# A change to a kernel

A Trainium2 kernel in raw Bass. Each change is traced through the code before it is run; then its result is given, and at the end why.

## The inputs

From the reference program:

~~~python
D_MODEL = 2048
BATCH = 1
SEQ = 512
DEPTH = 2
DEC_BATCH = 8
DEC_SEQ = 1
PAST_LEN = 4096
PAGE_SIZE = 128
HEAD_DIM = 128
H_HG = 4
H_ML = 6
H_RT = 6
W_HG = H_HG * HEAD_DIM
W_ML = H_ML * HEAD_DIM
W_RT = H_RT * HEAD_DIM
D_MIX = W_HG + W_ML + W_RT
CONV_W = 4
HG_CHUNK = 16
CHUNK = 64
ROPE_BASE = 10000.0
EPS = 1e-6
COL_SIZES = (W_HG, W_HG, W_HG,
             W_ML, W_ML, W_ML, H_ML, H_ML,
             W_RT, W_RT, W_RT,
             D_MIX)
N_IN = sum(COL_SIZES)
kernel_name = 'hymba_hgrn2_mlstm_retnet_step'
_drawn_inputs = setup_inputs
def setup_inputs(seed: int = 0) -> dict:
    key = jax.random.key(seed)
    ks = jax.random.split(key, 24)
    def nrm(k, shape, s):
        return s * jax.random.normal(k, shape, dtype=jnp.float32)
    return {
        'x_prompt': nrm(ks[0], (BATCH, SEQ, D_MODEL), 1.0),
        'x_sample': nrm(ks[1], (DEC_BATCH, DEC_SEQ, D_MODEL), 1.0),
        'state_hgrn': nrm(ks[2], (DEPTH, DEC_BATCH, H_HG, HEAD_DIM, HEAD_DIM), 0.5),
        'state_mlstm_C': nrm(ks[3], (DEPTH, DEC_BATCH, H_ML, HEAD_DIM, HEAD_DIM), 0.5),
        'state_mlstm_n': nrm(ks[4], (DEPTH, DEC_BATCH, H_ML, HEAD_DIM), 0.5),
        'state_mlstm_m': nrm(ks[5], (DEPTH, DEC_BATCH, H_ML), 1.0),
        'state_mlstm_conv': nrm(ks[6], (DEPTH, DEC_BATCH, CONV_W - 1, 2 * W_ML), 1.0),
        'state_ret': nrm(ks[7], (DEPTH, DEC_BATCH, H_RT, HEAD_DIM, HEAD_DIM), 0.5),
        'c_prompt': nrm(ks[8], (BATCH, D_MODEL), 1.0),
        'c_sample': nrm(ks[9], (DEC_BATCH, D_MODEL), 1.0),
        'g_norm': 1.0 + nrm(ks[10], (DEPTH, D_MODEL), 0.02),
        'w_ada': nrm(ks[11], (DEPTH, D_MODEL, 3 * D_MODEL), 0.5 * D_MODEL ** -0.5),
        'b_ada': nrm(ks[12], (DEPTH, 3 * D_MODEL), 0.02),
        'w_in': nrm(ks[13], (DEPTH, D_MODEL, N_IN), D_MODEL ** -0.5),
        'hgrn_lb': nrm(ks[14], (DEPTH, W_HG), 1.0),
        'mlstm_conv_w': nrm(ks[15], (DEPTH, CONV_W, 2 * W_ML), CONV_W ** -0.5),
        'mlstm_conv_b': nrm(ks[16], (DEPTH, 2 * W_ML), 0.02),
        'mlstm_b_i': nrm(ks[17], (DEPTH, H_ML), 0.1),
        'mlstm_b_f': jnp.linspace(3.0, 6.0, H_ML, dtype=jnp.float32)[None, :] + nrm(ks[18], (DEPTH, H_ML), 0.1),
        'mlstm_skip': 1.0 + nrm(ks[19], (DEPTH, W_ML), 0.02),
        'w_gn': 1.0 + nrm(ks[20], (DEPTH, D_MIX), 0.02),
        'w_out': nrm(ks[21], (DEPTH, D_MIX, D_MODEL), D_MIX ** -0.5),
        'g_final': 1.0 + nrm(ks[22], (D_MODEL,), 0.02),
    }
def setup_inputs(seed=0):
    import zlib
    import numpy as np
    out = dict(_drawn_inputs(seed))
    spreads = {}
    factors = {'mlstm_skip': 8.0, 'w_gn': 8.0, 'g_final': 2.826}
    for name, (base, spread) in spreads.items():
        noise = np.random.default_rng([zlib.crc32(name.encode()), seed]).standard_normal(out[name].shape)
        drawn = base * np.exp(spread * noise) if base else spread * noise
        out[name] = __import__('jax').numpy.asarray(drawn.astype(out[name].dtype))
    for name, factor in factors.items():
        out[name] = (out[name] * factor).astype(out[name].dtype)
    return out
~~~

## The kernel

This version passes the check below. Parts that the changes do not touch are left out, as marked.

~~~python
from contextlib import ExitStack
import numpy as np
import concourse.bass as bass
from concourse import mybir
F32 = mybir.dt.float32
F32R = mybir.dt.float32r
U8 = mybir.dt.uint8
ALU = mybir.AluOpType
ACT = mybir.ActivationFunctionType
P = 128
DEPTH, D, T, NS, HD = 2, 2048, 512, 8, 128
KB = D // P
TOK = T + NS
HALF = TOK // 2
CH = 128
NC = T // CH
H_HG, H_ML, H_RT = 4, 6, 6
NH = H_HG + H_ML + H_RT
W_HG, W_ML, W_RT = H_HG * HD, H_ML * HD, H_RT * HD
COL_HG = (W_HG, 0, 2 * W_HG)
COL_ML = (3 * W_HG, 3 * W_HG + W_ML, 3 * W_HG + 2 * W_ML)
COL_GATES = 3 * W_HG + 3 * W_ML
COL_RT = tuple(COL_GATES + 2 * H_ML + j * W_RT for j in range(3))
COL_Z = COL_GATES + 2 * H_ML + 3 * W_RT
CONV_W = 4
PAD = CONV_W - 1
EPS = 1e-6
SCALE = HD ** -0.5
PAST = 4096
LEVELS = 7
ADA_N = 512
ADA_GROUPS = 2 * D // ADA_N
ADA_K = 2
ADA_PIECES = KB // ADA_K
ADA_SLOTS = 5
ADA_PAIRS = ADA_GROUPS * ADA_PIECES // 2
FIRST_PIECES = 32
SESSIONS = 32
RAW = 4
LOW_CUT = 4
LOW_FIRST = 4
TILES = 4 * NH + KB
R_GN, R_SKIP, R_CW = 0, NH, NH + H_ML
R_CB = R_CW + CONV_W * 2 * H_ML
R_NORM = R_CB + 2 * H_ML
R_LB = R_NORM + KB
N_PRM = R_LB + DEPTH * H_HG
N_BIAS = 3 * KB + KB
C_ID, C_NEG = 0, 128
C_SUM = 256
C_ONE = C_SUM + 9
C_PAIR = C_ONE + 128
N_CST = C_PAIR + 2
HC_D, HC_IN, HC_ST, HC_CD, HC_G = 0, 128, 640, 641, 645
N_HC = 653
GR = 98
KINDS = ["rt"] + ["hg"] * H_HG + ["ml"] * H_ML + ["rt"] * (H_RT - 1)
FIRST_ML = KINDS.index("ml")
BASE = {"hg": 0, "ml": H_HG, "rt": H_HG + H_ML}
COUNT = {"hg": H_HG, "ml": H_ML, "rt": H_RT}
COLS = {"hg": COL_HG, "ml": COL_ML, "rt": COL_RT}
STORES = {"hg": 2, "ml": 9, "rt": 2}
def stores_before(g):
    l, h = divmod(g, NH)
    per_layer = 3 + sum(STORES[k] for k in KINDS)
    return l * per_layer + 1 + sum(STORES[k] for k in KINDS[:h]) + (2 if h > FIRST_ML else 0)
# ... lines 67 to 99 left out
def program(nc, x_prompt, x_sample, st_hg, st_c, st_n, st_m, st_conv, st_rt, c_prompt, c_sample, g_norm,
# ... lines 101 to 103 left out
    with ExitStack() as ctx:
        def sb(name, *shape, dt=F32):
            return ctx.enter_context(nc.sbuf_tensor(name, list(shape), dt))
        def sem(name):
            return ctx.enter_context(nc.semaphore(name))
        pj = ctx.enter_context(nc.psum_tensor("pj", [P, 4, 512], F32))
        mx = ctx.enter_context(nc.psum_tensor("mx", [P, 4, 512], F32))
        cst = sb("cst", P, N_CST)
        lmask = sb("lmask", P, LEVELS * 128, dt=U8)
        with nc.sbuf_tensor("rows", [P, 2 * KB * TOK], F32) as rows_t:
# ... lines 114 to 118 left out
        with nc.sbuf_tensor("weight_pieces", [P, 4 * KB * P], F32) as pieces_t:
            pass
        whi = sb("whi", P, 2, KB * P, dt=F32R)
        wlo = sb("wlo", P, 2, KB * P, dt=F32R)
        xv = sb("xv", P, 2 * (PAD + TOK) + 3 * TOK)
        x0, x1 = xv[:, 0:PAD + TOK], xv[:, PAD + TOK:2 * (PAD + TOK)]
        v, q, k = (xv[:, 2 * PAD + m * TOK:2 * PAD + (m + 1) * TOK] for m in (2, 3, 4))
        t1, t2, t3, t4 = (sb(n, P, TOK) for n in ("t1", "t2", "t3", "t4"))
        with nc.sbuf_tensor("whi_third", [P, LEVELS * T], F32R) as third_t:
            pass
        whi_third = third_t[:, T * 2 + 384:T * 2 + 384 + KB * P]
        lev = sb("lev", P, LEVELS, T)
        qd, dt = sb("qd", P, T), sb("dt", P, T)
        z, zw = sb("z", P, TOK), sb("zw", P, TOK)
        a = t1[:, 0:T].rearrange("p (c t) -> p c t", c=NC)
        kt = t2[:, 0:T].rearrange("p (c t) -> p c t", c=NC)
        vt = v[:, 0:NC * (HD + 1)].rearrange("p (c t) -> p c t", c=NC)
        ho = k[:, 0:T].rearrange("p (c t) -> p c t", c=NC)
        st = sb("st", P, NC, HD + 1)
        ss2 = sb("ss", P, 2, NS, HD)
        ct = sb("ct", P, HD)
        big = lev[:, 4:6, :].rearrange("p a b -> p (a b)")
        r6, iw6 = (o[0:H_ML, n, 0:T] for n in (4, 5))
        levf = lev[:].rearrange("p a b -> p (a b)")
        q_pairs = levf[:, 0:2 * HD]
        rope_t = levf[:, 2 * HD:2 * HD + 2 * TOK]
        iw = levf[:, 2 * HD + 2 * TOK:2 * HD + 2 * TOK + T]
        hc2 = sb("hc", P, 2, N_HC)
        cvr = sb("cvr", NS * PAD, 2, HD)
        cvc = sb("cvc", P, 2, NS * PAD)
        cvo = sb("cvo", PAD + NS, 2, HD)
        nr2 = sb("nr", P, 2, HD)
        sr = sb("sr", P, 3, HD)
        sw = sb("sw", P, HD)
        sm = sb("sm", P, 64)
        bst = sb("bst", P, NC + 1, 6)
        bag = sb("bag", P, NC + 1, 2)
        rstd = sb("rstd", P, NC + 1)
        prm = sb("prm", P, N_PRM)
# ... lines 158 to 177 left out
        y_kept = nc.dram_tensor("y_kept", [DEPTH, P, KB * TOK], F32, kind="Internal").ap()
        rows_kept = nc.dram_tensor("rows_kept", [DEPTH, 2 * H_ML, T], F32, kind="Internal").ap()
        def y_tile(n):
            return (x0, x1)[n][:, 0:TOK] if n < 2 else (t1, t2, t3, t4)[n % 4][:]
# ... lines 182 to 202 left out
        z_quarter = sem("z_quarter")
        xt_ready, xt_taken = sem("xt_ready"), sem("xt_taken")
        silu_log, silu_sig, silu_exp = sem("silu_log"), sem("silu_sig"), sem("silu_exp")
        sct_made, sct_ready, sct_taken = sem("sct_made"), sem("sct_ready"), sem("sct_taken")
        init_done, lb_diff, lb_ln = sem("init_done"), sem("lb_diff"), sem("lb_ln")
        lb_log, lb_exp = sem("lb_log"), sem("lb_exp")
        prm_tr, prm_taken = sem("prm_tr"), sem("prm_taken")
        ada_taken, ada_sum = sem("ada_taken"), sem("ada_sum")
        ms_ready, rs_made = sem("ms_ready"), sem("rs_made")
        sq_acc, sq_sum = sem("sq_acc"), sem("sq_sum")
        h_hi, hn_ready, h_ready, hs_ready = sem("h_hi"), sem("hn_ready"), sem("h_ready"), sem("hs_ready")
        taken = sem("taken")
        out_added = sem("out_added")
        head_done = sem("head_done")
        ps = {n: sem("p_" + n) for n in ("score", "tr", "u", "o", "back", "cback",
                                         "conv", "ostr")}
        vs = {n: sem("v_" + n) for n in ("qk", "a", "chain", "ss", "ho", "blk", "lev", "pred",
                                         "conv_q", "conv_k", "ls", "lsz", "r", "qd", "osc", "nrow", "kw", "d1", "var")}
        as_ = {n: sem("a_" + n) for n in ("vt", "kt", "sr", "l1", "kk", "cvc",
                                          "cvo", "dt", "lg", "silu", "lgz", "z", "ct", "rs")}
        gsem = {n: sem("g_" + n) for n in ("proj", "a1", "v1", "a2", "tr", "col", "v2")}
        stored, hist_in, rope_in = sem("stored"), sem("hist_in"), sem("rope_in")
        state_in, nrow_in, hc_in = ([sem(f"{n}{j}") for j in range(2)] for n in ("state_in", "nrow_in", "hc_in"))
        fin_n, fin_t, out_st = sem("fin_n"), sem("fin_t"), sem("out_st")
        fin_acc, fin_sum, fin_ms, fin_rs = sem("fin_acc"), sem("fin_sum"), sem("fin_ms"), sem("fin_rs")
        fin_act, fin_dve = sem("fin_act"), sem("fin_dve")
        xrow = rows_t[:, 0:4 * D].rearrange("p (b d) -> p b d", b=4)
        half_h = KB * TOK // 2
        crow, srow = rows_t[0:9, 2 * half_h:2 * half_h + D], rows_t[0:NS, 2 * half_h + D:2 * half_h + 2 * D]
        piece_at = [raw[:, 2 * j:2 * j + 2, :].rearrange("p a b -> p (a b)") for j in range(2)]
        piece_at += [pieces_t[:, j * D:(j + 1) * D] for j in range(4)]
        piece_at += [rows_t[:, x:x + D] for x in (0, D, half_h, half_h + D, 3 * half_h, 3 * half_h + D)]
        piece_slot = [0, 1, 2, 3, 4, 5, 10, 11, 6, 7, 8, 9, 10, 11, 6, 7, 8, 9, 10, 11, 6, 7, 8, 9, 10, 11, 8, 9, 10, 11, 8, 9]
        yrow, ysrow = xrow, srow
        FIN = [(0, m) for m in range(4)] + [(4, m) for m in range(4)] + [(b, m) for b in range(1, 4) for m in range(4)]
        def fin_bank(i):
            return (mx[:, 0], mx[:, 1], pj[:, 0], pj[:, 1], mx[:, 2], pj[:, 2], pj[:, 3])[i % 7]
        def fin_out(i):
            b, m = FIN[i]
            return ysrow[:, m * 512:(m + 1) * 512] if b == 4 else yrow[:, b, m * 512:(m + 1) * 512]
        def fin_rows(i):
            return slice(0, NS if FIN[i][0] == 4 else P)
        def fin_freed(e, i):
            e.wait_ge(fin_dve if i % 2 else fin_act, i // 2 + 1)
        def scorec(l, h, x):
            per = [LEVELS + 1 if k == "hg" else 1 for k in KINDS]
            return l * sum(per) + sum(per[:h]) + x
        def fold(m):
            if m == 0:
                return t3[:, 0:T]
            if m == LEVELS:
                return sm[:, 16:16 + NC]
            return dt[:, T - (T >> (m - 1)):T - (T >> m)]
        def kdec(m):
            return k[:, 0:T] if m == 0 else lev[:, m - 1, :]
        def ada_slot(piece):
            s = piece % ADA_SLOTS
            first = 2 * ADA_N * s if s < 3 else (2 * (PAD + TOK) if s == 3 else 0)
            at = (levf if s < 3 else xv)[:, first:first + 2 * ADA_N]
            return at.rearrange("p (k n) -> p k n", k=ADA_K)
        def ada_quarter(pair):
            return 3 + pair * 53 // 31
        def loads_of(piece):
            return piece_slot[:piece].count(piece_slot[piece])
        def session_of(h, x):
            return 3 * (h - FIRST_ML) + x
        def head_of(l, h):
            kind = KINDS[h]
            i = KINDS[:h].count(kind)
            return kind, i, i + l * COUNT[kind], l * NH + h, l * TILES + 4 * h
        def same_parity(g):
            l, h = divmod(g, NH)
            return sum(KINDS[x % NH] == KINDS[h] and x % 2 == g % 2 for x in range(g + 1))
        def o_ready(e, l, kb):
            if kb < LOW_FIRST:
                e.wait_ge(o_lo_first, l * LOW_FIRST + kb + 1)
            else:
                e.wait_ge(o_lo, l * (KB - LOW_FIRST) + kb - LOW_FIRST + 1)
        def high_of(t):
            return whi_third if t % TILES == 2 else whi[:, t % 2, :]
        def ht(g, j):
            return g * 4 + j + 3
        block = ctx.enter_context(nc.Block())
        @block.sync
        def _(e):
            def load(t, par, src):
                e.wait_ge(lo_done, t - 1)
                for b in range(2):
                    e.dma_start(raw[:, 2 * par + b, :].rearrange("p (k n) -> p k n", k=KB // 2),
                                src[:, b * KB // 2:(b + 1) * KB // 2, :]).then_inc(raw_in[par], 16)
            def params(l):
                for r0, r1, src in (
                        (R_GN, R_SKIP, w_gn[l].rearrange("(r d) -> r d", d=HD)),
                        (R_SKIP, R_CW, skip[l].rearrange("(r d) -> r d", d=HD)),
                        (R_CW, R_CB, conv_w[l].rearrange("j (r d) -> (j r) d", d=HD)),
                        (R_CB, R_NORM, conv_b[l].rearrange("(r d) -> r d", d=HD)),
                        (R_NORM, R_LB, g_norm[l].rearrange("(r d) -> r d", d=HD)),
                        (R_LB, N_PRM, hgrn_lb.rearrange("l (r d) -> (l r) d", d=HD))):
                    e.dma_start(prow[r0:r1, :], src).then_inc(prm_in, 16)
                e.dma_start(brow[0:3 * KB, :], b_ada[l].rearrange("(r d) -> r d", d=HD)).then_inc(prm_in, 16)
                e.dma_start(brow[3 * KB:N_BIAS, :], g_final.rearrange("(r d) -> r d", d=HD)).then_inc(prm_in, 16)
            def first_tiles(l):
                for j in range(2):
                    col = COLS[KINDS[0]][j]
                    for b in range(2):
                        e.dma_start(raw[:, 2 * j + b, :].rearrange("p (k n) -> p k n", k=KB // 2),
                                    w_in[l].rearrange("(k p) n -> p k n", p=P)[:, b * KB // 2:(b + 1) * KB // 2, col:col + HD]
                                    ).then_inc(raw_in[j], 16)
# ... lines 311 to 339 left out
            for l in range(DEPTH):
# ... lines 341 to 352 left out
                def fetch(h):
# ... lines 354 to 357 left out
                    if kind == "ml":
                        if n:
                            e.wait_ge(as_["cvc"], n)
                        for j in range(2):
                            cs = slice(i * HD + j * W_ML, (i + 1) * HD + j * W_ML)
                            e.dma_start(cvr[:, j, :], st_conv[l, :, :, cs].rearrange("b r d -> (b r) d")).then_inc(hist_in, 16)
                        for s in range(2):
                            e.dma_start(nr2[s:GR:32, g % 2, :], st_n[l, s::2, i, :]).then_inc(nrow_in[g % 2], 16)
                    if kind == "rt":
                        e.dma_start(hc2[:, g % 2, :], hc_d[i]).then_inc(hc_in[g % 2], 16)
# ... lines 368 to 421 left out
                    def gate_load(x):
                        session = session_of(h, x)
                        if h < FIRST_ML or session >= SESSIONS:
                            return
                        if session == 0:
                            e.wait_ge(prm_taken, 2 * (l + 1))
                            e.wait_ge(head_done, l * NH + FIRST_ML + 1)
                        e.wait_ge(gate_used, l * SESSIONS + session)
                        block, k = divmod(session, 8)
                        for j, at in enumerate((gate_a, gate_b)):
                            e.dma_start(at, w_ada[l].rearrange("(k p) n -> p k n", p=P)
                                        [:, 2 * k + j, 2 * D + 512 * block:2 * D + 512 * (block + 1)]).then_inc(gate_in[j], 16)
# ... lines 434 to 453 left out
                def y_load(n):
                    if n < 2:
                        e.wait_ge(vs["qk"], (l + 1) * NH)
                    elif n < 6:
                        e.wait_ge(head_done, (l + 1) * NH + 1)
                    else:
                        e.wait_ge(out_added, l * KB + n - 3)
                    e.dma_start(y_tile(n), y_kept[l, :, n * TOK:(n + 1) * TOK]).then_inc(y_first[n] if n < 2 else y_in[n % 4], 16)
                def ada_load(piece):
                    if piece == 4:
                        e.wait_ge(out_added, l * KB + 2)
                    if piece >= ADA_SLOTS:
                        e.wait_ge(ada_used, piece - ADA_SLOTS + 1)
                    n, s = divmod(piece, ADA_PIECES)
                    e.dma_start(ada_slot(piece), w_ada[1].rearrange("(k p) n -> p k n", p=P)
                                [:, ADA_K * s:ADA_K * (s + 1), n * ADA_N:(n + 1) * ADA_N]).then_inc(adb_in[piece % ADA_SLOTS], 16)
                def ada_loads(first, quarters):
                    if l:
                        return first
                    upto = min(2 * sum(ada_quarter(p) < quarters for p in range(ADA_PAIRS)) + ADA_SLOTS, 2 * ADA_PAIRS)
                    for piece in range(first, upto):
                        ada_load(piece)
                    return max(first, upto)
# ... lines 477 to 511 left out
            def low(t, par):
                e.wait_ge(hi_done, t + 1)
                if t % TILES == 2:
                    e.wait_ge(tile_done, t - 1)
                w = raw[:, 2 * par:2 * par + 2, :].rearrange("p a b -> p (a b)")
                for c in range(LOW_CUT):
                    cs = slice(c * KB * P // LOW_CUT, (c + 1) * KB * P // LOW_CUT)
                    last = e.tensor_tensor(wlo[:, par, cs], w[:, cs], high_of(t)[:, cs].bitcast(F32), ALU.subtract)
                last.then_inc(lo_done, 1)
            def low_o(l, kb):
                e.wait_ge(o_hi, l * KB + kb + 1)
                e.tensor_tensor(hl[:, kb, :], o[:, kb, :], hh[:, kb, :].bitcast(F32), ALU.subtract).then_inc(o_lo, 1)
# ... lines 524 to 537 left out
        def _(e):
            def quarter(par, part, ready=None, parts=4):
                for kb in range(KB // parts * part, KB // parts * (part + 1)):
                    if ready is not None:
                        ready(kb)
                    for m, (w, x) in enumerate(((whi, hh), (whi, hl), (wlo, hh))):
                        for b in range(2):
                            last = e.matmul(pj[:, 2 * par + b, 0:HALF], w[:, par, kb * P:(kb + 1) * P],
                                            x[:, kb, b * HALF:(b + 1) * HALF],
                                            start=(kb == 0 and m == 0), stop=(kb == KB - 1 and m == 2))
                return last
            def tr(out, src, n):
                return e.transpose(out, src, cst[0:n, C_ID:C_ID + n])
            def turn(out, src, n):
                return e.matmul(out, src, cst[0:n, C_ID:C_ID + n], start=True, stop=True)
# ... lines 553 to 570 left out
            def norm(n):
                e.wait_ge(sq_acc, n + 1)
                if n:
                    e.wait_ge(prm_taken, 4)
                for b in range(2):
                    last = e.matmul(mx[:, (2, 3)[b] if n == 0 else (0, 3)[b], 0:HALF], ones,
                                    zw[:, b * HALF:(b + 1) * HALF], start=True, stop=True)
                last.then_inc(sq_sum, 1)
            for l in range(DEPTH):
                t0 = l * TILES
                def params():
                    e.wait_ge(prm_in, 128)
                    tr(mx[:, 1, 0:N_PRM], prow[0:N_PRM, :], N_PRM)
                    tr(mx[:, 1, 128:128 + N_BIAS], brow[0:N_BIAS, :], N_BIAS).then_inc(prm_tr, 1)
                def params_next():
                    e.wait_ge(prm_in, (l + 2) * 128)
                    tr(mx[:, 3, 0:N_PRM], prow[0:N_PRM, :], N_PRM)
                    tr(mx[:, 3, 128:128 + N_BIAS], brow[0:N_BIAS, :], N_BIAS).then_inc(prm_tr, 1)
                def first_piece(p):
                    e.wait_ge(piece_in[piece_slot[p]], 16 * (loads_of(p) + 1))
# ... lines 591 to 608 left out
                def block_columns(b):
                    e.wait_ge(block_taken, b + 1)
                    if b == 0:
                        e.wait_ge(ms_ready, 1)
                    for c in range(2 if b else 4):
                        src = z[:, (2 * (b - 1) + c) * P:(2 * (b - 1) + c + 1) * P] if b else zw[:, c * P:(c + 1) * P]
                        at = (2 * (b - 1) + c) * P if b else c * P
                        last = tr(mx[:, 3 if b else 2, at:at + P], src, P)
                    last.then_inc(block_tr, 1)
                def gate_session(h, x):
                    session = session_of(h, x)
                    if session >= SESSIONS:
                        return
                    e.wait_ge(head_done, l * NH + h + 1)
                    for i, at in enumerate((gate_a, gate_b)):
                        e.wait_ge(gate_in[i], 16 * (l * SESSIONS + session + 1))
                        for j in range(4):
                            last = e.matmul(mx[32 * j:32 * j + 32, 3, x * P:(x + 1) * P], sct[:, 2 * (session % 8) + i, :],
                                            at[:, j * P:(j + 1) * P], start=(i == 0), stop=(i == 1))
                    last.then_inc(gate_used, 1)
                def ada_columns(n, at, bank, before):
                    e.wait_ge(ada_taken, before + n + 1)
                    for c in range(4):
                        last = e.matmul(mx[:, bank, (4 * n + c) * 9:(4 * n + c) * 9 + 9],
                                        at[n % 2][:, c * P:(c + 1) * P], ssum, start=True, stop=True)
                    last.then_inc(ada_sum, 1)
# ... lines 635 to 663 left out
                def tile_wait(t, j, g):
                    e.wait_ge(lo_done, t + 1)
                    e.wait_ge(taken, g * 4 + (j + 1))
                def tile(t, j, g, hooks):
                    tile_wait(t + j, j, g)
                    for part in range(8):
                        last = quarter(j % 2, part, parts=8)
                        if part == 7:
                            last.then_inc(tile_done, 1)
                        elif part % 2 and j == 3 and g % NH == NH - 1:
                            last.then_inc(z_quarter, 1)
                        for hook in hooks.get(part, ()):
                            hook()
                def third(t, g):
                    e.wait_ge(hi_done, t + 1)
                    e.wait_ge(taken, g * 4 + 3)
                    for m, (w, x) in enumerate(((whi_third, hh), (whi_third, hl), (wlo[:, 0, :], hh))):
                        if m == 2:
                            e.wait_ge(lo_done, t + 1)
                        for kb in range(KB):
                            for b in range(2):
                                last = e.matmul(pj[:, b, 0:HALF], w[:, kb * P:(kb + 1) * P], x[:, kb, b * HALF:(b + 1) * HALF],
                                                start=(kb == 0 and m == 0), stop=(kb == KB - 1 and m == 2))
                    last.then_inc(tile_done, 1)
# ... lines 688 to 700 left out
                def gate_rows_project():
                    e.wait_ge(head_done, l * NH + 2)
                    e.wait_ge(gates_in, (l + 1) * 64)
                    for kb in range(KB):
                        for m, x in enumerate((hh, hl)):
                            for j in range(4):
                                last = e.matmul(mx[32 * j:32 * j + H_ML, 0, 0:HALF], gw[:, kb, (j % 2) * H_ML:(j % 2 + 1) * H_ML],
                                                x[:, kb, (j // 2) * HALF:(j // 2 + 1) * HALF].bitcast(F32),
                                                start=(kb == 0 and m == 0), stop=(kb == KB - 1 and m == 1))
                    last.then_inc(gsem["proj"], 1)
                def gate_columns():
                    e.wait_ge(gsem["v2"], l + 1)
                    e.wait_ge(head_done, l * NH + FIRST_ML)
                    for what, rows in enumerate((g_u, g_src, g_floor)):
                        for c in range(NC):
                            tr(mx[:, 1, (what * NC + c) * 8:(what * NC + c) * 8 + H_ML], rows[:, c * CH:(c + 1) * CH], H_ML)
                    for what in range(3):
                        for j in range(4):
                            turn(mx[32 * j:32 * j + 2, 2, what * 8:what * 8 + H_ML], g8[:, what, 2 * j:2 * j + 2], H_ML)
                    e.matmul(mx[:, 3, 0:H_ML * NC], cst[0:H_ML, C_ONE:C_ONE + 128], g_diag[:, 0:H_ML * NC], start=True, stop=True)
                    e.matmul(mx[:, 3, 64:64 + H_ML * NS], cst[0:H_ML, C_ONE:C_ONE + 128], g_diag[:, 64:64 + H_ML * NS],
                             start=True, stop=True).then_inc(gsem["tr"], 1)
                def hooks_of(h):
                        kind, i, n, g, t = head_of(l, h)
                        ss, hc = ss2[:, g % 2], hc2[:, g % 2]
                        def sample_rows():
                            e.wait_ge(vs["qk"], g + 1)
                            for j, src in enumerate((x1 if kind == "hg" else q, k, v)):
                                s0 = PAD + T if (kind == "hg" and j == 0) else T
                                for s in range(4):
                                    last = turn(mx[32 * s:32 * s + 2, 3, j * HD:(j + 1) * HD],
                                                src[:, s0 + 2 * s:s0 + 2 * s + 2], P)
                            return last
                        def v_rows():
                            e.wait_ge(taken, ht(g, 2))
                            for c in range(NC):
                                tr(mx[:, 1, c * HD:(c + 1) * HD], v[:, c * CH:(c + 1) * CH], P)
                        def k_rows():
                            kw = kdec(LEVELS) if kind == "hg" else k
                            for c in range(NC):
                                tr(mx[:, 2, c * HD:(c + 1) * HD], kw[:, c * CH:(c + 1) * CH], P)
                        def rows():
                            if kind == "hg":
                                e.wait_ge(vs["kw"], n + 1)
                                e.wait_ge(vs["a"], g + 1)
                            else:
                                e.wait_ge(vs["qk"], g + 1)
                                if h >= FIRST_ML:
                                    e.wait_ge(gate_added, l * SESSIONS + min(session_of(h, 3), SESSIONS))
                            v_rows()
                            k_rows()
                            last = sample_rows()
                            if h + 1 < NH and KINDS[h + 1] == "ml":
                                e.wait_ge(hist_in, 32 * (l * H_ML + h + 2 - FIRST_ML))
                                for j in range(2):
                                    last = tr(mx[:, 3, 384 + 24 * j:384 + 24 * j + 24], cvr[:, j, :], NS * PAD)
                            last.then_inc(ps["tr"], 1)
                        def scores():
                            e.wait_ge(vs["qk"], g + 1)
                            if kind == "ml":
                                e.wait_ge(as_["cvo"], n + 1)
                                e.wait_ge(as_["dt"], n + 1)
                                e.wait_ge(vs["qd"], n + 1)
                            for c in range(NC):
                                last = e.matmul(mx[:, 0, c * CH:(c + 1) * CH], k[:, c * CH:(c + 1) * CH],
                                                q[:, c * CH:(c + 1) * CH], start=True, stop=True)
                            last.then_inc(ps["score"], 1)
                        def level_scores(vs_range):
                            def run():
                                for lv in vs_range:
                                    if lv < 0:
                                        e.wait_ge(as_["kk"], n + 1)
                                        e.wait_ge(taken, ht(g, 1))
                                    else:
                                        e.wait_ge(vs["lev"], n * LEVELS + (lv + 1))
# ... lines 776 to 778 left out
                                    for c in range(NC):
                                        for b in range(1 if lv + 1 == LEVELS else 2):
# ... lines 781 to 784 left out
                                            last = e.matmul(mx[64 * b:64 * b + 64, bank, 64 * c:64 * c + 64],
                                                            key[:, s0:s0 + 64], query, start=True, stop=True)
                                    last.then_inc(ps["score"], 1)
                            return run
                        def states_u():
                            e.wait_ge(vs["a"], g + 1)
                            e.wait_ge(vs["blk"], g + 1)
                            e.wait_ge(as_["vt"], g + 1)
                            e.wait_ge(as_["kt"], g + 1)
                            e.wait_ge(as_["sr"], g + 1)
                            w = HD + 1 if kind == "ml" else HD
                            for c in range(NC):
                                last = e.matmul(mx[:, c, 0:w], kt[:, c, :], vt[:, c, 0:w], start=True, stop=True)
                            lhs = sw if kind == "ml" else sr[:, 1, :]
                            for j in range(4):
                                r = slice(32 * j, 32 * j + 2)
                                last = e.matmul(mx[:, j, 256:512], lhs[r, :], big[r, 0:256], start=True, stop=True)
                            last.then_inc(ps["u"], 1)
                        def outputs():
                            e.wait_ge(vs["ss"], g + 1)
# ... lines 805 to 814 left out
                            else:
                                qs = x1[:, PAD + T:PAD + TOK] if kind == "hg" else q[:, T:TOK]
                                for j in range(4):
                                    last = e.matmul(mx[32 * j:32 * j + 2, 3, 256:512], qs[:, 2 * j:2 * j + 2],
                                                    ss[:, 2 * j:2 * j + 2, :].rearrange("p s v -> p (s v)"),
                                                    start=True, stop=True)
                            last.then_inc(ps["o"], 1)
                        def ml_os():
                            e.wait_ge(vs["osc"], n + 1)
                            for j in range(4):
                                last = turn(mx[32 * j:32 * j + 2, 2, 0:HD], sm[:, 40 + 2 * j:42 + 2 * j], P)
                            last.then_inc(ps["ostr"], 1)
                            tr(mx[:, 3, 128:256], st[:, NC - 1, 0:HD], P).then_inc(ps["cback"], 1)
                        def back():
                            if kind == "ml":
                                e.wait_ge(as_["ct"], n + 1)
                            e.wait_ge(vs["ho"], g + 1)
                            for c in range(NC):
                                tr(mx[:, 2, c * CH:(c + 1) * CH], ho[:, c, :], P)
                            tr(mx[:, 3, 0:GR], hos[0:GR, :], GR).then_inc(ps["back"], 1)
                        def ml_conv():
                            e.wait_ge(taken, ht(g, 1))
                            for j, src in enumerate((x0, x1)):
                                last = tr(mx[0:PAD + NS, 2, j * HD:(j + 1) * HD], src[:, T:T + PAD + NS], P)
                            last.then_inc(ps["conv"], 1)
                        if kind == "hg":
                            own = ({}, {2: (level_scores((-1, 0)),),
# ... lines 842 to 865 left out
                def out_part(n, part):
                    if part == 0:
                        e.wait_ge(lo_done, t0 + 4 * NH + n + 1)
                        if n >= 2:
                            e.wait_ge(out_added, l * KB + n - 1)
                        else:
                            e.wait_ge(taken, (l + 1) * NH * 4 + n + 1)
                    last = quarter(n % 2, part, (lambda kb: o_ready(e, l, kb)) if n == 0 else None)
                    if part == 3:
                        last.then_inc(tile_done, 1)
# ... lines 876 to 911 left out
            def turned(i):
                b, m = FIN[i]
                e.wait_ge(fin_n, 4 * m + 4)
                if i >= 7:
                    fin_freed(e, i - 7)
                n = NS if b == 4 else P
                for c in range(4):
                    src = o[:, 4 * m + c, T:TOK] if b == 4 else o[:, 4 * m + c, b * P:(b + 1) * P]
                    last = tr(fin_bank(i)[0:n, c * P:(c + 1) * P], src, P)
                last.then_inc(fin_t, 1)
# ... lines 922 to 933 left out
        def _(e):
            def act(out, in_, func, **kw):
                return e.activation(out, in_, func, **kw)
            e.preload_act_table_set("natural_log_exp_and_others")
            e.drain().then_inc(taken, 2)
            e.wait_ge(sct_ready, 1)
            c_cols, c_log = t1[:, 0:9 * KB], t2[:, 0:9 * KB]
# ... lines 941 to 948 left out
            e.wait_ge(sct_ready, 2)
            act(o[:, :, T:TOK], mx[:, 3, 0:NS * KB].rearrange("p (k s) -> p k s", s=NS), ACT.Copy).then_inc(sct_taken, 1)
            for kb in range(KB):
                e.wait_ge(xt_ready, kb + 1)
                act(o[:, kb, 0:T], pj[:, kb % 4, :], ACT.Copy).then_inc(xt_taken, 1)
            def high(t, half, par, used=True):
                e.wait_ge(raw_in[par], half * 32)
                if used:
                    e.wait_ge(tile_done, t - 1)
                act(high_of(t), raw[:, 2 * par:2 * par + 2, :].rearrange("p a b -> p (a b)"), ACT.Copy).then_inc(hi_done, 1)
            def high_o(l, kb):
                act(hh[:, kb, :], o[:, kb, :], ACT.Copy).then_inc(o_hi, 1)
            def norm(n):
                e.wait_ge(ms_ready, n + 1)
                act(t3[:], t3[:], ACT.Ln)
                e.drain()
                act(t3[:], t3[:], ACT.Exp, scale=-0.5).then_inc(rs_made, 1)
            def params(bank):
                act(prm[:], mx[:, bank, 0:N_PRM], ACT.Copy).then_inc(prm_taken, 1)
                act(bia[:], mx[:, bank, 128:128 + N_BIAS], ACT.Copy).then_inc(prm_taken, 1)
            def block_take(b):
                e.wait_ge(piece_used, KB + b * KB // 2)
                if b == 0:
                    act(zw[:, 0:T], mx[:, 0, :], ACT.Copy).then_inc(block_taken, 1)
                else:
                    act(z[:, 2 * (b - 1) * P:2 * b * P], mx[:, 2 - b, 0:2 * P], ACT.Copy).then_inc(block_taken, 1)
            for l in range(DEPTH):
                if l == 0:
# ... lines 977 to 983 left out
                else:
                    for j in range(2):
                        high(l * TILES + j, l * TILES // 2 + 1, j)
                    norm(l)
                def ada_take(n, at, banks, before):
                    e.wait_ge(ada_used, (before + n + 1) * ADA_PIECES)
                    if n >= 2:
                        e.wait_ge(ada_sum, before + n - 1)
                    act(at[n % 2][:, 0:512], banks[:, n % 2, :], ACT.Copy).then_inc(ada_taken, 1)
                for kb in range(KB):
                    e.wait_ge(hn_ready, l * KB + kb + 1)
# ... lines 995 to 1019 left out
                def gate_exps():
                    e.wait_ge(gsem["v1"], l + 1)
                    act(iw6, iw6, ACT.Exp)
                    act(g_src[:, 0:T], g_src[:, 0:T], ACT.Exp)
                    act(g_floor[:, 0:T], g_floor[:, 0:T], ACT.Exp, scale=-1.0)
                    act(g4[:, 2, :], g4[:, 2, :], ACT.Exp)
                    act(g8[:, 0:2, :], g8[:, 4:6, :], ACT.Exp)
                    act(g8[:, 2, :], g8[:, 3, :], ACT.Exp, scale=-1.0).then_inc(gsem["a2"], 1)
                def head(h):
                        kind, i, n, g, t0 = head_of(l, h)
                        hc = hc2[:, g % 2]
                        def take(j, dst, off, scale=1.0, swapped=None):
                            t = t0 + j
                            e.wait_ge(tile_done, t + 1)
                            for b in range(2):
                                cs = slice(b * HALF, (b + 1) * HALF)
                                last = act(dst[:, off + b * HALF:off + (b + 1) * HALF], pj[:, 2 * (j % 2) + b, 0:HALF],
                                           ACT.Copy, scale=scale)
                                if swapped is not None:
                                    act(swapped[0:64, cs], pj[64:128, 2 * (j % 2) + b, 0:HALF], ACT.Copy, scale=scale)
                                    last = act(swapped[64:128, cs], pj[0:64, 2 * (j % 2) + b, 0:HALF], ACT.Copy, scale=scale)
                            last.then_inc(taken, 1)
                            if h or j:
                                high(t + 2, (t + 2) // 2 + 1, j % 2)
                        def rows(scaled):
                            e.wait_ge(ps["tr"], g + 1)
                            act(sr[0:GR], mx[0:GR, 3, 0:3 * HD].rearrange("p (j d) -> p j d", j=3), ACT.Copy).then_inc(as_["sr"], 1)
                            if h + 1 < NH and KINDS[h + 1] == "ml":
                                act(cvc[:], mx[:, 3, 384:432].rearrange("p (j r) -> p j r", j=2), ACT.Copy).then_inc(as_["cvc"], 1)
                            act(vt[:, :, 0:HD], mx[:, 1, :].rearrange("p (c d) -> p c d", c=NC), ACT.Copy).then_inc(as_["vt"], 1)
                            if scaled == "ml":
                                for c in range(NC):
                                    last = act(kt[:, c, :], mx[:, 2, c * HD:(c + 1) * HD], ACT.Copy, scale=gcol[:, i, 1, c:c + 1])
                            else:
                                last = act(kt, mx[:, 2, :].rearrange("p (c d) -> p c d", c=NC), ACT.Copy,
                                           scale=hc[:, HC_ST:HC_ST + 1] if scaled == "rt" else 1.0)
                            last.then_inc(as_["kt"], 1)
                        def log1p_exp(dst, src):
                            act(dst, src, ACT.Abs)
                            e.drain()
                            act(dst, dst, ACT.Exp, scale=-1.0)
                            e.drain()
                            return act(dst, dst, ACT.Ln, bias=1.0)
                        def silu(dst, src, name, count):
                            e.wait_ge(vs[name], n + 1)
                            log1p_exp(dst, src).then_inc(as_["lg"], 1)
                            e.wait_ge(vs["ls"], count)
                            act(dst, dst, ACT.Exp).then_inc(as_["silu"], 1)
# ... lines 1068 to 1073 left out
                        elif kind == "ml":
# ... lines 1075 to 1078 left out
                            take(1, x1, PAD)
                            e.wait_ge(ps["conv"], n + 1)
                            e.wait_ge(stored, 16 * stores_before(g))
                            act(cvo[:], mx[0:PAD + NS, 2, 0:2 * HD].rearrange("p (j d) -> p j d", j=2), ACT.Copy).then_inc(as_["cvo"], 1)
                            silu(t4[:], t2[:], "conv_k", 2 * n + 2)
                            take(2, v, 0)
                            rows("ml")
                        else:
                            take(0, x0, PAD)
                            f = x0[:, PAD:PAD + TOK]
                            e.drain()
                            log1p_exp(t1[:], f).then_inc(as_["l1"], 1)
                            e.wait_ge(vs["d1"], n + 1)
                            act(t3[:], t2[:], ACT.Exp)
                            if g:
                                e.wait_ge(ps["back"], g)
                            act(k[:], t4[:], ACT.Exp, bias=lbc[:, 1, i:i + 1]).then_inc(as_["kk"], 1)
                            if h == 1:
                                gate_logs()
# ... lines 1098 to 1113 left out
                        if kind == "ml":
                            e.wait_ge(ps["cback"], n + 1)
                            e.wait_ge(stored, 16 * stores_before(g))
                            act(ct[:], mx[:, 3, 128:256], ACT.Copy).then_inc(as_["ct"], 1)
                        e.wait_ge(vs["lsz"], g + 1)
                        act(zw[:], zw[:], ACT.Exp).then_inc(as_["z"], 1)
# ... lines 1120 to 1145 left out
            for i in range(0, len(FIN), 2):
                b, r = FIN[i][0], fin_rows(i)
                e.wait_ge(fin_t, i + 1)
                act(fin_out(i), fin_bank(i)[r], ACT.Copy, scale=sm[r, b:b + 1]).then_inc(fin_act, 1)
        @block.vector
        def _(e):
            def tt(out, a_, b_, op):
                return e.tensor_tensor(out, a_, b_, op)
            def ts(out, a_, s1, s2, op0, op1=None):
                return e.tensor_scalar(out, a_, s1, s2, op0, op1) if op1 is not None else e.tensor_scalar(out, a_, s1, None, op0)
            def stt(out, a_, s, b_, op0, op1):
                return e.scalar_tensor_tensor(out=out, in0=a_, scalar=s, in1=b_, op0=op0, op1=op1)
            def bc(ap, axis, n):
                return ap.unsqueeze(axis).broadcast_to([*ap.shape[:axis], n, *ap.shape[axis:]])
            def absolute(out, a_):
                return stt(out, a_, -1.0, a_, ALU.mult, ALU.max)
            def chunk_sums(out, a_, r):
                for c in range(NC):
                    cs = slice(c * CH, (c + 1) * CH)
                    e.tensor_tensor_scan(out[:, cs], ones[r, :], a_[:, cs], 0.0, ALU.mult, ALU.add)
            M, A_, S_, MAX, MIN = ALU.mult, ALU.add, ALU.subtract, ALU.max, ALU.min
            e.memset(sct[:], 0.0)
            e.memset(g4[:], 0.0)
            e.memset(bag[:], 1.0)
            e.memset(gs[:], 1.0)
            e.memset(nr2[:], 0.0)
            e.memset(mx[:], 0.0)
            e.drain().then_inc(init_done, 1)
            e.sem_inc(head_done, 1)
            e.wait_ge(silu_log, 1)
            c_cols, c_log = t1[:, 0:9 * KB], t2[:, 0:9 * KB]
            stt(c_log, c_cols, 0.0, c_log, MIN, S_)
            e.drain().then_inc(silu_sig, 1)
            e.wait_ge(silu_exp, 1)
            tt(sct[:, :, 0:9], c_cols.rearrange("p (k s) -> p k s", s=9), c_log.rearrange("p (k s) -> p k s", s=9), M)
            e.drain().then_inc(sct_made, 1)
            def square(n):
                tt(zw[:] if n == 0 else z[:], o[:, n, :], o[:, n, :], M)
                e.drain()
                if n:
                    tt(zw[:], zw[:], z[:], A_)
                    e.drain()
            def norm(n):
                e.wait_ge(sq_sum, n + 1)
                for b in range(2):
                    ts(t3[:, b * HALF:(b + 1) * HALF], mx[:, (2, 3)[b] if n == 0 else (0, 3)[b], 0:HALF], 1.0 / D, EPS, M, A_)
                e.drain().then_inc(ms_ready, 1)
# ... lines 1193 to 1198 left out
            for l in range(DEPTH):
# ... lines 1200 to 1267 left out
                def gate_scans():
                    e.wait_ge(gsem["a1"], l + 1)
                    stt(g_f, g_f, 0.0, g_log, MIN, S_)
                    e.drain()
                    chunk_sums(g_b, g_f, slice(0, H_ML))
                    e.tensor_tensor_scan(g_m[:, 0:T], g_f[:, 0:T], g_i[:, 0:T], 0.0, A_, MAX)
                    tt(g8[:, 6, :], g_f[:, T:TOK], m6[:], A_)
                    e.drain()
                    tt(g8[:, 3, :], g8[:, 6, :], g_i[:, T:TOK], MAX)
                    e.drain()
# ... lines 1278 to 1294 left out
                def gate_diagonals():
                    G = slice(0, H_ML)
                    e.wait_ge(gsem["a2"], l + 1)
                    tt(g_diag[:, 0:H_ML * NC].rearrange("p (h c) -> p h c", c=NC), bc(g4[:, 2, :], 1, H_ML),
                       bc(cst[G, C_ID:C_ID + H_ML], 2, NC), M)
                    tt(g_diag[:, 64:64 + H_ML * NS].rearrange("p (h c) -> p h c", c=NS), bc(g8[:, 0, :], 1, H_ML),
                       bc(cst[G, C_ID:C_ID + H_ML], 2, NS), M)
                    e.drain().then_inc(gsem["v2"], 1)
                def gate_copies():
                    e.wait_ge(gsem["tr"], l + 1)
                    e.tensor_copy(gcol[:, :, 0:3, :].rearrange("p h w c -> p w c h"),
                                  mx[:, 1, 0:96].rearrange("p (w c x) -> p w c x", w=3, x=8)[:, :, :, 0:H_ML])
                    e.tensor_copy(gcol[:, :, 3, :], mx[:, 3, 0:H_ML * NC].rearrange("p (h c) -> p h c", c=NC))
                    for j in range(4):
                        rs = slice(32 * j, 32 * j + 2)
                        e.tensor_copy(gs[rs].rearrange("p h w -> p w h"),
                                      mx[rs, 2, 0:24].rearrange("p (w x) -> p w x", x=8)[:, :, 0:H_ML])
                    e.tensor_copy(gsb[:], mx[:, 3, 64:64 + H_ML * NS].rearrange("p (h s) -> p h s", s=NS))
                    e.drain().then_inc(gsem["col"], 1)
                def gate_sums(h):
                    if h >= FIRST_ML:
                        e.wait_ge(gate_used, l * SESSIONS + min(session_of(h, 3), SESSIONS))
                    for x in range(3 if h >= FIRST_ML else 0):
                        session = session_of(h, x)
                        if session < SESSIONS:
                            block, src = session // 8, mx[:, 3, x * P:(x + 1) * P]
                            if session % 8:
                                tt(gate_sum[:, block, :], gate_sum[:, block, :], src, A_)
                            else:
                                e.tensor_copy(gate_sum[:, block, :], src)
                            e.drain().then_inc(gate_added, 1)
# ... lines 1326 to 1333 left out
                        def log_sigmoid(dst, src, name):
                            stt(dst, src, 0.0, dst, MIN, S_)
                            e.drain().then_inc(vs[name], 1)
                        def blocks(src, dst):
                            tt(dst.rearrange("p (s d) -> p s d", s=2), bc(src, 1, 2), bc(pair, 2, HD), M)
                        def rope(j, dst):
                            e.wait_ge(taken, ht(g, j))
                            turned = (t3, t4)[j]
                            tt(dst[:], (x0, x1)[j][:, PAD:PAD + TOK], rope_t[:, 0:TOK], M)
                            tt(turned[:], turned[:], rope_t[:, TOK:2 * TOK], M)
                            e.drain()
                            tt(dst[:], dst[:], turned[:], A_)
                            e.drain()
# ... lines 1347 to 1403 left out
                            def paired(ap, m):
                                return ap.rearrange("p (n s x) -> p n s x", s=2, x=1 << (m - 1))
                            def folded(m, s):
                                return fold(m - 1)[:, s::2].unsqueeze(2).broadcast_to([P, T >> m, 1 << (m - 1)])
                            def k_step(m):
                                new, old = paired(kdec(m), m), paired(kdec(m - 1), m)
                                tt(new[:, :, 0, :], old[:, :, 0, :], folded(m, 1), M)
                                e.tensor_copy(new[:, :, 1, :], old[:, :, 1, :])
                            def q_step(m):
                                w = paired(qd[:], m)
                                tt(w[:, :, 1, :], w[:, :, 1, :], folded(m, 0), M)
# ... lines 1415 to 1434 left out
                            e.sem_inc(vs["qk"], 1)
# ... lines 1436 to 1562 left out
                        def by_pair(ap):
                            return ap.rearrange("p (j s) -> p j s", s=2)
# ... lines 1565 to 1613 left out
_IN = ["x_prompt", "x_sample", "state_hgrn", "state_mlstm_C", "state_mlstm_n", "state_mlstm_m", "state_mlstm_conv",
       "state_ret", "c_prompt", "c_sample", "g_norm", "w_ada", "b_ada", "w_in", "hgrn_lb", "mlstm_conv_w",
       "mlstm_conv_b", "mlstm_b_i", "mlstm_b_f", "mlstm_skip", "w_gn", "w_out", "g_final"]
def _states(b):
    return [(DEPTH, b, H_HG, HD, HD), (DEPTH, b, H_ML, HD, HD), (DEPTH, b, H_ML, HD), (DEPTH, b, H_ML),
            (DEPTH, b, PAD, 2 * W_ML), (DEPTH, b, H_RT, HD, HD)]
_OUT = [(1, T, D), (NS, 1, D)] + _states(1) + _states(NS)
def kernel(**inputs):
# ... lines 1622 to 1626 left out
    for name, arr in given:
        arrays["in_" + name] = arr
        args.append(nc.dram_tensor("in_" + name, arr.shape, mybir.dt.from_np(arr.dtype), kind="ExternalInput").ap())
    for i, shape in enumerate(_OUT):
        args.append(nc.dram_tensor(f"out_{i}", shape, F32, kind="ExternalOutput").ap())
# ... lines 1632 to 1635 left out
~~~

## The check

Each version is built for the chip and then run in the instruction-level simulator with its race detector on. The run must end, and the outputs must be finite and agree with the reference within bounds. A version can fail by a data race, a semaphore race, a deadlock, NaN or inf, wrong values, a read of memory that it has not written, or a refusal by the build. The simulator fills memory that was never written with NaN and refuses most reads of bytes that still belong to an earlier tile.

## Change 1, to the kernel above

~~~diff
--- before.py
+++ after.py
@@ -136,6 +136,7 @@
         ho = k[:, 0:T].rearrange("p (c t) -> p c t", c=NC)
         st = sb("st", P, NC, HD + 1)
         ss2 = sb("ss", P, 2, NS, HD)
+        apart = sb("apart", P, 3, 4 * 32)
         ct = sb("ct", P, HD)
         big = lev[:, 4:6, :].rearrange("p a b -> p (a b)")
         r6, iw6 = (o[0:H_ML, n, 0:T] for n in (4, 5))
@@ -218,7 +219,7 @@
                                          "conv", "ostr")}
         vs = {n: sem("v_" + n) for n in ("qk", "a", "chain", "ss", "ho", "blk", "lev", "pred",
                                          "conv_q", "conv_k", "ls", "lsz", "r", "qd", "osc", "nrow", "kw", "d1", "var")}
-        as_ = {n: sem("a_" + n) for n in ("vt", "kt", "sr", "l1", "kk", "cvc",
+        as_ = {n: sem("a_" + n) for n in ("vt", "kt", "sr", "apart", "l1", "kk", "cvc",
                                           "cvo", "dt", "lg", "silu", "lgz", "z", "ct", "rs")}
         gsem = {n: sem("g_" + n) for n in ("proj", "a1", "v1", "a2", "tr", "col", "v2")}
         stored, hist_in, rope_in = sem("stored"), sem("hist_in"), sem("rope_in")
@@ -725,11 +726,9 @@
                         ss, hc = ss2[:, g % 2], hc2[:, g % 2]
                         def sample_rows():
                             e.wait_ge(vs["qk"], g + 1)
-                            for j, src in enumerate((x1 if kind == "hg" else q, k, v)):
-                                s0 = PAD + T if (kind == "hg" and j == 0) else T
-                                for s in range(4):
-                                    last = turn(mx[32 * s:32 * s + 2, 3, j * HD:(j + 1) * HD],
-                                                src[:, s0 + 2 * s:s0 + 2 * s + 2], P)
+                            e.wait_ge(as_["apart"], g + 1)
+                            for j, at in enumerate((1, 2, 0)):
+                                last = tr(mx[0:GR, 3, j * HD:(j + 1) * HD], apart[:, at, 0:GR], P)
                             return last
                         def v_rows():
                             e.wait_ge(taken, ht(g, 2))
@@ -1041,7 +1040,19 @@
                             last.then_inc(taken, 1)
                             if h or j:
                                 high(t + 2, (t + 2) // 2 + 1, j % 2)
+                        def by_four(ap):
+                            return ap.rearrange("p m (j x) -> p m j x", x=ap.shape[2] // 4)[:, :, :, 0:2]
                         def rows(scaled):
+                            if g:
+                                e.wait_ge(ps["tr"], g)
+                            vqk = xv[:, 2 * (PAD + TOK):2 * (PAD + TOK) + 3 * TOK].rearrange("p (m t) -> p m t", m=3)[:, :, T:TOK]
+                            if scaled == "hg":
+                                act(by_four(apart[:, 1:2, :]), by_four(x1[:, PAD + T:PAD + TOK].unsqueeze(1)), ACT.Copy)
+                                last = act(by_four(apart[:, 0:3:2, :]), by_four(vqk[:, 0:3:2, :]), ACT.Copy)
+                            else:
+                                e.wait_ge(vs["qk"], g + 1)
+                                last = act(by_four(apart[:]), by_four(vqk), ACT.Copy)
+                            last.then_inc(as_["apart"], 1)
                             e.wait_ge(ps["tr"], g + 1)
                             act(sr[0:GR], mx[0:GR, 3, 0:3 * HD].rearrange("p (j d) -> p j d", j=3), ACT.Copy).then_inc(as_["sr"], 1)
                             if h + 1 < NH and KINDS[h + 1] == "ml":
@@ -1167,6 +1178,7 @@
             e.memset(sct[:], 0.0)
             e.memset(g4[:], 0.0)
             e.memset(bag[:], 1.0)
+            e.memset(apart[:], 0.0)
             e.memset(gs[:], 1.0)
             e.memset(nr2[:], 0.0)
             e.memset(mx[:], 0.0)
~~~

### Trace

1. The hunks, in order.
 - New SBUF tensor `apart`, [128, 3, 128] fp32, 1536 bytes per partition.
 - New semaphore `a_apart`.
 - `sample_rows` on TensorE: twelve `turn` matmuls into `mx` bank 3, partitions 32s..32s+1, become a wait on `as_["apart"]` and three `tr` transposes of `apart[:, at, 0:98]` into `mx[0:98, 3, j*128:(j+1)*128]`.
 - ScalarE `rows`: a wait on `ps["tr"] >= g`, then copies of the sample columns of x1/q, k, v into `apart`, then an increment of `a_apart`.
 - VectorE: `e.memset(apart[:], 0.0)` before `init_done`.

2. Space. The growth is 1.5 KiB per partition. Many `sb` lines are left out, so no total can be formed. One more semaphore is added to the list.

3. Shapes in `by_four`. For `apart[:]`, shape [128,3,128], x = 32; the result is [128,3,4,2], at columns 32j, 32j+1. For `vqk` = [128,3,8], x = 2; the result is [128,3,4,2]. Source sample 2j+i goes to column 32j+i. The old code put samples 2s, 2s+1 on partitions 32s, 32s+1. Transposing columns 0..97 puts column 32j+i on partition 32j+i, and the last column needed is 97 = GR-1. The mapping agrees.

4. Which slot holds which operand? `v, q, k` are at `2*PAD + m*TOK` with m = 2, 3, 4. So v starts at 6+1040 = 1046, q at 1566, k at 2086. `vqk` starts at `2*(PAD+TOK)` = 2*523 = 1046. So slots are 0 = v, 1 = q, 2 = k. `enumerate((1, 2, 0))` gives j=0 from q, j=1 from k, j=2 from v, as in the old `(q, k, v)`. The end is 1046+1560 = 2606, the tensor's width.

5. The hg case. `x1[:, PAD+T:PAD+TOK].unsqueeze(1)` is [128,1,8], which goes to `apart[:, 1:2]`, the query slot. `apart[:, 0:3:2]` takes slots 0 and 2, and `vqk[:, 0:3:2]` takes v and k. These agree with the old `x1, k, v`. Each access pattern has dims (partition, m, j, 2), at most four, with the partition in dim 0.

6. Is the transpose legal? `tr(out, src, n)` uses `cst[0:n, C_ID:C_ID+n]` with n = 128: the identity is 128x128, `src` is [128, 98], and `out` is [98, 128]. `tr(mx[0:PAD+NS, 2, ...], src[:, T:T+PAD+NS], P)` has the same form. fp32 in and out, 512 bytes, inside one bank.

7. Accumulation bits. The three transposes write columns 0..383 of bank 3 on partitions 0..97, four quadrants. Per the Trainium skill's PSUM page a starting matmul clears bits over its bank and quadrants, not data. The old turns were `start=True, stop=True`, single-shot, so the bits matter only to an open group. `gate_session` holds `start=(i == 0)` groups in `mx[32j:32j+32, 3]`; its two matmuls at i=0 and i=1 sit in one function with the loop over j inside, so it closes before any call to `sample_rows` on the same queue. That group is not disturbed.

8. Wider writes. The old code wrote only two partitions per quadrant; the new code also writes zeros on partitions 2..31, 34..63, 66..95 of columns 0..383. Who else holds data there? `gate_session` writes `mx[32*j:32*j+32, 3, x*P:(x+1)*P]`, exactly columns 0..383, all 32 rows, read later by `gate_sums` on VectorE. For ml and later rt heads `rows` in TensorE waits `gate_added >= l*32 + min(session_of(h,3), 32)` under `h >= FIRST_ML`, ahead of `sample_rows`. The condition sits in the non-hg arm; with FIRST_ML = 5, all h >= 5 are non-hg. So the session data is consumed first. The cvc transposes occupy 384..431, untouched. `gate_columns` writes bank 3 columns 0..23 and 64..111 over 128 partitions and `gate_copies` reads them; the old turns overlapped these columns too, on partitions 0, 1, 32 and so on, so the order between them had to hold before, and the semaphore is per instruction.

9. Do other readers rely on partitions outside the pairs? `act(sr[0:GR], mx[0:GR, 3, 0:3*HD])` reads all 98 rows. They now hold zeros, finite, from the memset of `apart`. `states_u` uses rows `slice(32*j, 32*j+2)` only. Garbage rows became zeros, which harms nothing printed.

10. The memset. It precedes `e.drain().then_inc(init_done, 1)`. Does ScalarE's first write of `apart` come after it? ScalarE waits on `sct_ready`, and further on `silu_log`/`silu_exp` lines partly left out. VectorE does `sct_made` by a drain after the memset; ScalarE's first head needs `hn_ready`, produced by VectorE far later. The chain `init_done` → `head_done` → VectorE's `drain` → increments that ScalarE waits on orders it. TensorE reads after `as_["apart"]`, so the memset is behind that also.

11. Semaphore trips. g=0: no `ps["tr"]` wait; ScalarE copies, `a_apart` = 1; TensorE waits for 1, transposes, `ps["tr"]` = 1. g=1: ScalarE waits `ps["tr"] >= 1`, already met by the prior `e.wait_ge(ps["tr"], g + 1)`. g=31: waits 31, count becomes 32, TensorE waits 32. The increment is on the last activation; ScalarE is strict FIFO, and in the hg arm the first copy (query) has no increment of its own. Completion in order on one engine is what the preceding code uses in `act(t3...)` chains only with drains, since those are read after write. A later increment on the same in-order queue follows the earlier instruction; `take` likewise increments on its `last` activation.

12. Are the sources ready in the non-hg arm? `wait_ge(vs["qk"], g+1)` covers q and k from VectorE. v comes from ScalarE's own `take(2, v, 0)`, just ahead of `rows("ml")`. Is there a drain between? In `take`, the last `act` writes `v[:, HALF:TOK]`, columns 260..519, and increments `taken`; then `if h or j: high(t + 2, ...)` issues another activation after waits on `raw_in` and `tile_done`. `rows` then waits on `ps["tr"]` and `vs["qk"]`, and its copy reads v columns 512..519. No wait covers `taken`. Is this read after write on the same engine ordered?

13. The Trainium skill's VectorE page says a same-engine read-after-write without a semaphore is not safe, and names a ScalarE accumulator case measured stale. The kernel itself puts `e.drain()` between dependent activations: `log1p_exp` and `norm`. So the race rule applies to ScalarE. TensorE's old reader waited `e.wait_ge(taken, ht(g, 2))` in `v_rows`; the new reader on ScalarE has neither it nor a drain. Does some other wait transitively imply the v write? `vs["qk"]` is produced by VectorE for g; for ml VectorE needs `taken` of tiles 0 and 1 and the silu of k, not v. `ps["tr"] >= g` is for the previous head. `high(t+2)` waits `tile_done >= t+1`, from TensorE, already met before `take(2)` wrote v. So for ml nothing printed orders it.

14. The other arms. For hg the v read has also no wait; `act(k[:], t4[:], ACT.Exp, ...)` is ScalarE's own, with lines 1098 to 1113 left out, where a drain could stand. The rt call lies in 1068 to 1073, left out. The ml arm is fully printed around `take(2, v, 0)` and `rows("ml")`, and `rows` itself holds no drain.

15. Forecast. Deadlock, space and values close. The riskiest access is ScalarE's read of `v[:, T:TOK]` straight after its own write with no drain or `taken` wait, in the ml arm. The race detector should report two accesses to `xv` that nothing orders; the kernel's own drains between dependent activations suggest it follows same-engine order. A data race is the likely first failure.

Verdict before the run: it fails with a data race (chance of passing: 17 in 100).

### Result

The version failed with a data race.

~~~text
RaceCondition: Single-core race (core 0)
READ(xv) without proper synchronization with prior op WRITE(xv) which is Activation instruction #63, but this READ is only synchronized with Activation instructions through #60.
Prior Instruction I-22365 : ACT Activation out=[dt.float32@xv_set+1306:[[2606, 128], [1, 260]]] in=[dt.float32@pj_set+512:[[2048, 128], [1, 260]], 0, 1, 0] func=ActivationFunctionType.Copy  update:S[taken]++1
Current Instruction I-22371 : ACT Activation wait:S[v_qk]>=1 out=[dt.float32@apart_set:[[384, 128], [32, 12], [1, 2]]] in=[dt.float32@xv_set+1558:[[2606, 128], [520, 3], [1, 8]], 0, 1, 0] func=ActivationFunctionType.Copy  update:S[a_apart]++1
~~~

## Trying a fix

Steps 12 and 13 found this: I-22365 is `take(2, v, 0)` writing its second half, Activation #63; I-22371 reads it through `vqk`, ordered only through #60. ScalarE must complete its own writes before copying. The hg arm shares the slip and also lacks the old `vs["qk"]` wait.

~~~diff
--- before.py
+++ after.py
@@ -1046,4 +1046,6 @@
                             if g:
                                 e.wait_ge(ps["tr"], g)
+                            e.wait_ge(vs["qk"], g + 1)
+                            e.drain()
                             vqk = xv[:, 2 * (PAD + TOK):2 * (PAD + TOK) + 3 * TOK].rearrange("p (m t) -> p m t", m=3)[:, :, T:TOK]
                             if scaled == "hg":
@@ -1051,5 +1053,4 @@
                                 last = act(by_four(apart[:, 0:3:2, :]), by_four(vqk[:, 0:3:2, :]), ACT.Copy)
                             else:
-                                e.wait_ge(vs["qk"], g + 1)
                                 last = act(by_four(apart[:]), by_four(vqk), ACT.Copy)
                             last.then_inc(as_["apart"], 1)
~~~

The drain completes ScalarE's writes of v, and in the hg arm of k and x1, before either copy. The shared `vs["qk"]` wait covers VectorE's writes. It should add no deadlock: ScalarE already stopped in `rows` at `ps["tr"]`, which TensorE raises only after the same count. The remaining risk is a second race hidden by the first, likely over `mx` bank 3, where the transposes now write more partitions. Chance of passing: 80 in 100.

The patched version passed the check.

The pass confirms that ordering ScalarE's own writes before the copy cures the race; the patched version was not run on a chip. It adds more order than needed: `e.drain()` also waits for the activation that `high` issues after the take, where a `taken` wait would name the write alone. The try's account of the hg arm guessed at left-out lines, and its moved `vs["qk"]` wait holds back the hg copies; the drain and the moved wait were not tested apart. In the other arms the `vs["qk"]` wait stood before the copy already, so there the drain is the only new order.

## Why change 1 failed

The deciding rule is in the message: queue order between two activations on ScalarE does not count as synchronisation. Before the change the reader was TensorE, and `v_rows()`, run before `sample_rows()`, held `e.wait_ge(taken, ht(g, 2))`.

For a chip the matter is open: the Trainium skill measured stale same-engine reads, mainly on VectorE, where one intervening VectorE op removed them. Here `high` puts an activation between.

The trace in hindsight. Steps 12 and 13 decided it: they found that the read of v columns 512 to 519 has neither a drain nor a `taken` wait.

Step 15 is false in "straight after its own write": for j = 2 `take` calls `high`, so another activation lies between, as step 12 itself notes. Its place, "in the ml arm", is not where the fault was met first: a wait for `v_qk` at 1 means g = 0, the rt head, whose call step 14 put in left-out lines.

Step 13's claim that VectorE needs "`taken` of tiles 0 and 1 and the silu of k, not v" rested on left-out lines. Step 14's doubt about the hg reads did too; the patched version drains before both arms' copies, so its pass does not show whether those reads raced.

Step 10 is wrong if it has ScalarE wait on `silu_log` and `silu_exp`: in the printed code VectorE waits for both. Its conclusion about the memset does not rest on that.

To carry over. When a read that another engine's queue used to make behind a wait is moved to the engine that produced the source, check that a wait which covers the producing instruction, or a drain, still stands before the read, because this checker does not take in-order issue on ScalarE as synchronisation.
